# A change to a kernel

A Trainium2 kernel in raw Bass. Each change is traced through the code before it is run; then its result is given, and at the end why.

## The inputs

From the reference program:

~~~python
D_MODEL = 1024
BATCH = 1
SEQ = 128
DEPTH = 1
DEC_BATCH = 1
DEC_SEQ = 256
PAST_LEN = 128
GRID_W = 64
D_MIX = D_MODEL
D_RNN = D_MIX // 2
D_FOURIER = D_MIX - D_RNN
RNN_HEADS = 8
RNN_HEAD_DIM = D_RNN // RNN_HEADS
CONV_W = 4
CONV_LEFT = 2
RG_C = 8.0
FOURIER_GROUPS = 4
FOURIER_GROUP_DIM = D_FOURIER // FOURIER_GROUPS
D_IN = 2 * D_RNN + D_FOURIER
N_GROUPS = 4
EXPERTS_PER_GROUP = 4
N_EXPERTS = N_GROUPS * EXPERTS_PER_GROUP
TOP_K = 2
D_EXPERT = D_MODEL // 2
ALPHA = (2.0 * DEPTH) ** 0.25
BETA = (8.0 * DEPTH) ** -0.25
LN_EPS = 1e-5
N_MOD = 6
kernel_name = "hybrid_rglru_fnet_hmoe_flow_step"
~~~

The reference program's inputs, by name, type and shape:

~~~text
x_prompt: float32 [1, 128, 1024]
x_sample: float32 [1, 256, 1024]
state_rglru: float32 [1, 1, 2, 512]
c: float32 [1, 1024]
c_ctx: float32 [1024]
ln_in_g: float32 [1024]
ln_in_b: float32 [1024]
w_ada: float32 [1, 1024, 6144]
b_ada: float32 [1, 6144]
w_in: float32 [1, 1024, 1536]
conv_w: float32 [1, 4, 512]
conv_b: float32 [1, 512]
rg_wa: float32 [1, 2, 8, 64, 64]
rg_ba: float32 [1, 2, 512]
rg_wi: float32 [1, 2, 8, 64, 64]
rg_bi: float32 [1, 2, 512]
rg_lam: float32 [1, 2, 512]
fn_w: float32 [1, 4, 128, 128]
fn_b: float32 [1, 512]
w_out: float32 [1, 1024, 1024]
ln1_g: float32 [1, 1024]
ln1_b: float32 [1, 1024]
router_g_w: float32 [1, 1024, 4]
router_g_b: float32 [1, 4]
router_e_w: float32 [1, 1024, 16]
router_e_b: float32 [1, 16]
ex_w_gate: float32 [1, 16, 1024, 512]
ex_w_up: float32 [1, 16, 1024, 512]
ex_w_down: float32 [1, 16, 512, 1024]
ln2_g: float32 [1, 1024]
ln2_b: float32 [1, 1024]
~~~

## The kernel

This version passes the check below. Parts that the changes do not touch are left out, as marked.

~~~python
from contextlib import ExitStack
import numpy as np
import concourse.bass as bass
from concourse import mybir
F32 = mybir.dt.float32
F32R = mybir.dt.float32r
BF16 = mybir.dt.bfloat16
I32 = mybir.dt.int32
ALU = mybir.AluOpType
ACT = mybir.ActivationFunctionType
AX = mybir.AxisListType
P = 128
D = 1024
KD = D // P
SEQ = 128
LAT = 256
TOK = SEQ + LAT
NT = TOK // P
# ... lines 19 to 21 left out
NE = 16
# ... lines 23 to 37 left out
NP1 = 17
HALF = P // 2
# ... lines 40 to 46 stand in the diff
G2_AT = NE - 3
WROW_AT = 4
C_ID = 0
C_COD16 = 128
C_COD4 = C_COD16 + 16
C_SUM = C_COD4 + 4
# ... lines 53 to 59 stand in the diff
NDFT = F_TRI + 2 * P
A_C, A_CTX, A_BADA, A_LNG, A_LNB, A_CW, A_CB, A_L1G, A_L1B, NA = 0, 8, 16, 64, 72, 80, 96, 100, 108, 116
B_BA, B_BI, B_LAM, B_ST, B_FB, NB = 0, 8, 16, 24, 32, 36
SH1, SC1, G1, SH2, SC2, G2 = range(6)
def constants():
    c = np.zeros((P, NCONST), np.float32)
    c[:, C_ID:C_ID + P] = np.eye(P)
    c[:, C_IOTA:C_IOTA + NSLOT] = np.arange(NSLOT)
    c[:, C_COD16:C_COD16 + NE] = NE - np.arange(NE)
    c[:, C_COD4:C_COD4 + NG] = NG - np.arange(NG)
    c[:, C_ROW] = np.arange(P) % HALF
# ... lines 71 to 76 stand in the diff
        c[q::32, C_LG + q] = 1
    def dft(n):
        a = 2 * np.pi * (np.outer(np.arange(n), np.arange(n)) % n) / n
        return np.cos(a) / np.sqrt(n), np.sin(a) / np.sqrt(n)
# ... lines 81 to 94 left out
def build(nc, t):
    ctx = ExitStack()
    with ctx:
        def sem(name):
            return ctx.enter_context(nc.semaphore(name))
        def at(name, off, shape, dt=F32):
            return nc.alloc_sbuf_tensor_at(name, shape, dt, offset=off)
# ... lines 102 to 105 left out
        xn = at("xn", o, [P, NT, D])
        o += NT * D * 4
        place = [o]
        def keep(name, shape, dt=F32):
            n = int(np.prod(shape[1:])) * (2 if dt == BF16 else 4)
            n = (n + 31) // 32 * 32
            place[0] += n
            return at(name, place[0] - n, shape, dt)
        cst = keep("cst", [P, NCONST])
# ... lines 115 to 120 stand in the diff
        cond = keep("cond", [P, KD, 2])
        cond32 = keep("cond32", [P, KD, 38])
        cmod = keep("cmod", [P, 2, KD, 2])
        bga = keep("bga", [P, 16])
        spl = keep("spl", [P, 6, 8])
        stat = keep("stat", [P, NT, 16])
        stin = keep("stin", [P, 16])
        small = keep("small", [P, 8])
        pw = keep("pw", [P, 2, NT])
# ... lines 130 to 140 left out
        rt = keep("rt", [P, 8, NT, NE])
        rs = keep("rs", [P, 12, NT])
        seltmp = at("seltmp", router0, [P, TOK])
        A0 = place[0]
# ... lines 145 to 160 stand in the diff
        xs = [at("xs0", A0 + 26624, [P, KD, CAP]), at("xs1", A0 + 30720, [P, KD, CAP])]
        sg = at("sg", A0 + 34816, [P, FE])
        hid = at("hid", A0 + 36864, [P, FE])
        hTs = at("hTs", A0 + 38912, [P, KF, CAP])
# ... lines 165 to 185 left out
        fnw = at("fnw", o, [P, FG, P]); o += FG * P * 4
        hfb = at("hfb", o, [P, 2, W]); o += 2 * W * 4
# ... lines 188 to 194 stand in the diff
        o += max(3 * 4 * W * 4, 2 * D * 4)
        xc = at("xc", o, [P, CR, W]); o += CR * W * 4
        xpad = at("xpad", o, [P, CR, XW + 1])
        fold = at("fold", o, [P, FG, TOK]); o += CR * (XW + 1) * 4
# ... lines 199 to 205 left out
        PS = ctx.enter_context(nc.psum_tensor("PS", [P, 8, 512], F32))
        s = {n: sem(n) for n in (
# ... lines 208 to 218 stand in the diff
            "g2_ps g2_sb fin_done wrow_ps wrow_sb wsum_a wsum_b p_ps z_done "
# ... lines 220 to 225 stand in the diff
        def need(eng, name, value):
            if isinstance(value, int) and value <= 0:
                return
            eng.wait_ge(s[name], value)
# ... lines 230 to 247 left out
        ADA_GROUPS = [(0,), (1,), (2, 3), (4, 5), (6, 7, 8, 9), (10, 11)]
# ... lines 249 to 269 left out
        def tokens_of(eng, e):
            return eng.value_load(cnt[0:1, 1 + e:2 + e], min_val=0, max_val=TOK)
# ... lines 272 to 293 left out
        def _(sp):
            for i in range(NT):
                tokens = t["x_prompt"][0] if i == 0 else t["x_sample"][0, (i - 1) * P:i * P]
                sp.dma_start(xn[:, i, :], tokens).then_inc(x_in[i], 16)
                if i > 0:
                    sp.dma_start(pos[:, i - 1, :], t["pos"][(i - 1) * P:i * P]).then_inc(pos_in[i - 1], 16)
            for u, (src, c0) in enumerate(p1_units):
                if u >= RING:
                    sp.wait_ge(s["p1_used"], used_before.get(u, u + 1 - RING))
# ... lines 303 to 332 left out
            for i in range(NT):
                sp.wait_ge(s["fin_done"], i + 1)
                dst = t["y_prompt"][0] if i == 0 else t["y_sample"][0, (i - 1) * P:i * P]
# ... lines 336 to 338 left out
        def _(act):
# ... lines 340 to 344 left out
            def link(ins):
                n_step[0] += 1
                ins.then_inc(s["act_step"], 1)
                act.wait_ge(s["act_step"], n_step[0])
# ... lines 349 to 359 left out
            def ada_rows(g):
                act.wait_ge(s["p1_used"], ADA_COUNT[ADA_GROUPS[g][-1]])
                need(act, "modT_ps", g)
                act.copy(mrow[:, :], PS[:, ADA_BANK[g], :]).then_inc(s["mrow_sb"], 1)
# ... lines 364 to 400 left out
            for w in range(12):
                if w in GATE_WITHIN:
                    gate(GATE_WITHIN[w])
                if w % 4 == 3:
                    act.wait_ge(s["p1_used"], 5 + w // 4)
# ... lines 406 to 409 left out
                if w < 4:
                    act.copy(xpad[:, c, 2:2 + W], src).then_inc(s["win_sb"], 1)
                elif w < 8:
                    act.copy(xf[:, c, :], src).then_inc(s["win_sb"], 1)
                else:
                    act.copy(gr[:, c, :], src).then_inc(s["win_sb"], 1)
# ... lines 416 to 419 left out
                if w == 8:
                    act.wait_ge(s["maps_ps"], 1)
                    act.copy(maps[:, :, :], PS[:, 6:8, :]).then_inc(s["maps_sb"], 1)
            def z_copy(g):
                act.wait_ge(s["z_ps"], g + 1)
                if g >= 2:
                    act.wait_ge(s["f_ps"], g - 1)
                act.copy(Z[:, g % 2, :], PS[:, 6 + g % 2, 0:TOK]).then_inc(s["z_sb"], 1)
# ... lines 428 to 430 left out
            for r, n in enumerate(("ln_in_g", "ln_in_b")):
# ... lines 432 to 437 stand in the diff
            ada_rows(4)
            act.wait_ge(s["yr_done"], CR)
            act.wait_ge(s["row_ps"], 1)
            act.wait_ge(s["modT_ps"], 5)
            act.copy(mrow[0:KD, 0:2 * P], PS[0:KD, 6, 0:2 * P]).then_inc(s["row_sb"], 1)
            act.wait_ge(s["row_sb"], 1)
# ... lines 444 to 448 left out
            act.wait_ge(s["row_ps"], 2)
            act.copy(mrow[0:KD, :], PS[0:KD, 6, :]).then_inc(s["row_sb"], 1)
            act.wait_ge(s["row_sb"], 2)
            act.dma_start(t["row_scratch"][2:6].rearrange("r (k n) -> k r n", n=P),
                          mrow[0:KD, :].rearrange("k (r n) -> k r n", n=P)).then_inc(s["mod2_out"], 16)
            act.wait_ge(s["yf_sb"], FG)
# ... lines 455 to 459 left out
            for k, n in enumerate(("ln1_g", "ln1_b")):
                act.dma_start(rows[:, 6 + k, :], t[n].partition_broadcast(P)).then_inc(s["ln1_in"], 16)
            root(NT)
            def h2_copies(i):
# ... lines 464 to 489 stand in the diff
            act.activation(rt[:, 6, :, 0:NG], rt[:, 5, :, 0:NG], ACT.Exp).then_inc(s["pos_pool"], 1)
            act.activation(rs[:, 5, :], rs[:, 4, :], ACT.Exp).then_inc(s["pos_pool"], 1)
            counts = {}
            def x_in(e):
# ... lines 494 to 505 stand in the diff
                    act.copy(dst[:, 0:KD // 2, 0:HALF], xTa[:, :, bass.ds(off, HALF)])
                    act.copy(dst[:, KD // 2:, 0:HALF], xTb[:, :, bass.ds(off, HALF)]).then_inc(s["xs_ready"], 1)
                def many():
# ... lines 509 to 531 stand in the diff
                fork(act, counts[e],
                     lambda: act.activation(sg[:, 0:FE // 2], PS[:, 0, 0:FE // 2], ACT.Tanh, scale=0.5)
                     .then_inc(s["sg_done"], 1),
                     lambda: act.activation(sg[:, :], PS[:, 0, :], ACT.Tanh, scale=0.5).then_inc(s["sg_done"], 1))
            def hid_out(e):
# ... lines 537 to 539 left out
                fork(act, counts[e],
                     lambda: act.copy(hTs[:, 0:2, :], PS[:, 2, 0:2 * P].rearrange("p (c n) -> p c n", n=P))
                     .then_inc(s["hts_done"], 1),
                     lambda: act.copy(hTs[:, :, :], PS[:, 2, :].rearrange("p (c n) -> p c n", n=P))
                     .then_inc(s["hts_done"], 1))
            def y_out(e):
                used(act, unit(e, 2))
# ... lines 547 to 554 stand in the diff
                if e < LAST - 1:
                    fork(act, counts[e],
                         lambda: act.copy(dst[:, 0:512], PS[:, 3, :]).then_inc(s["yh_done"], 1),
                         lambda: act.copy(dst[:, :], both).then_inc(s["yh_done"], 1))
                    return
                act.wait_ge(s["wsum_b"], e - LAST + 2)
                w = wl[:, e % 2:e % 2 + 1]
# ... lines 562 to 569 stand in the diff
                act.wait_ge(s["g2_ps"], n + 1)
                act.copy(g2r[:, n // 2, (n % 2) * 512:(n % 2 + 1) * 512], PS[:, 7, :]).then_inc(s["g2_sb"], 1)
            for e in range(NE):
# ... lines 573 to 576 left out
                if e in (WROW_AT, WROW_AT + 1):
                    act.wait_ge(s["wrow_ps"], e - WROW_AT + 1)
                    act.copy(wrow[:, e - WROW_AT, :], PS[:, 7, 0:TOK]).then_inc(s["wrow_sb"], 1)
# ... lines 580 to 590 left out
            def again(k, pb, e):
# ... lines 592 to 594 left out
                act.copy(xs[0][:, KD // 2:, :], xTb[:, :, bass.ds(off, CAP)]).then_inc(s["ov_xs"], 1)
# ... lines 596 to 598 left out
                act.copy(hTs[:, :, :], PS[:, 2, :].rearrange("p (c n) -> p c n", n=P)).then_inc(s["ov_hts"], 1)
                act.wait_ge(s["ov_y"], k + 1)
                act.copy(yh[:, :], PS[:, 3:5, :].rearrange("p a n -> p (a n)")).then_inc(s["ov_yh"], 1)
            def moments(i):
                act.wait_ge(s["z_done"], i + 1)
                need(act, "mom_sq", i)
                act.activation(gsum[:, :], y12[:, i, :], ACT.Copy, accum_out=stat[:, i, 0:1]).then_inc(s["mom_sum"], 1)
                act.wait_ge(s["mom_sum"], i + 1)
                act.activation(stat[:, i, 1:2], stat[:, i, 0:1], ACT.Copy, scale=-1.0 / D).then_inc(s["mom_mean"], 1)
# ... lines 608 to 622 left out
        def _(dve):
# ... lines 624 to 628 left out
            def link(ins):
                step(ins)
                dve.wait_ge(s["dve_step"], n_step[0])
# ... lines 632 to 640 left out
            def token_var(i):
                dve.wait_ge(x_in[i], 16)
# ... lines 643 to 683 left out
            def mod_out(n):
                c0 = ADA[n][0] * KD + 4 * ADA[n][1]
                g = GROUP_OF[n]
                b0, size, m = ada_base(g), len(ADA_GROUPS[g]), n - ADA_GROUPS[g][0]
                dve.wait_ge(s["modT_ps"], max(g + 1, 2))
                dve.tensor_tensor(modT[:, c0:c0 + 4, :],
                                  PS[:, 7, b0:b0 + 8 * size].rearrange("p (n g s) -> p n g s", g=size, s=2)[:, :, m, :],
                                  cols[:, A_BADA + c0:A_BADA + c0 + 4].unsqueeze(2).broadcast_to([P, 4, 2]),
                                  ALU.add).then_inc(s["mod_sb"], 1)
            def modulate(hf):
# ... lines 694 to 706 left out
                for k in range(k0, k0 + 4):
                    for q, (c0, n) in enumerate(SEG):
                        last = dve.tensor_scalar(hT[:, k, c0:c0 + n], hT[:, k, c0:c0 + n], cmod[:, 0, k, q:q + 1],
# ... lines 710 to 728 left out
            def folds():
# ... lines 730 to 741 left out
                dve.nop().then_inc(s["fold_done"], 1)
# ... lines 743 to 748 left out
            def fourier_out(g):
                dve.wait_ge(s["f_ps"], g + 1)
                dve.tensor_scalar(yfs[:, g, :], PS[:, g, 0:TOK], cols[:, NA + B_FB + g:NA + B_FB + g + 1], None,
                                  ALU.add).then_inc(s["yf_sb"], 1)
            for b in range(2):
# ... lines 754 to 769 left out
                for it in range(4 * b, 4 * b + 4):
# ... lines 771 to 783 left out
                    dve.tensor_copy(stin[:, 4 * d + c:4 * d + c + 1], hfb[:, d, edge:edge + 1]).then_inc(s["state_done"], 1)
# ... lines 785 to 788 left out
                    dve.wait_ge(s["state_done"], it + 1)
                    if b:
                        fourier_out(it - 4)
            dve.wait_ge(s["p1_used"], 7)
            dve.wait_ge(s["gelu_th"], 1)
            for c in range(CR):
# ... lines 795 to 800 left out
                dve.nop().then_inc(s["yr_done"], 1)
# ... lines 802 to 807 stand in the diff
            sc2 = modT[:, SC2 * KD:SC2 * KD + KD, :]
            sh2 = modT[:, SH2 * KD:SH2 * KD + KD, :]
            g1col = cols[:, A_L1G:A_L1G + KD].unsqueeze(2).broadcast_to([P, KD, 2])
# ... lines 811 to 814 left out
            dve.tensor_tensor(sc2, sc2, g1col, ALU.mult).then_inc(s["mod2_done"], 1)
            dve.wait_ge(s["lnin_in"], 32)
            for i in range(NT):
                link(dve.tensor_tensor(xn[:, i, :], xn[:, i, :], lnin[:, 0, :], ALU.mult))
# ... lines 819 to 828 stand in the diff
                if i < NT - 1:
                    dve.wait_ge(s["mix_ps"], i + 1)
                    link(dve.tensor_tensor(m, mixed, rows[:, 1 if i else 0, :], ALU.mult))
                    link(dve.scalar_tensor_tensor(out=x, in0=x, scalar=ALPHA, in1=m, op0=ALU.mult, op1=ALU.add))
                    norm_var(x, stat[:, i, :])
                else:
                    for h in range(2):
                        to = slice(512 * h, 512 * (h + 1))
                        dve.wait_ge(s["p1_used"], 14 + h)
# ... lines 838 to 848 left out
                step(dve.scalar_tensor_tensor(out=m, in0=x, scalar=stat[:, i, 12:13], in1=rows[:, 2 + q, :],
                                              op0=ALU.subtract, op1=ALU.mult))
# ... lines 851 to 860 stand in the diff
                                   rb[:, :].unsqueeze(1).broadcast_to([P, NT, 20]), ALU.add))
# ... lines 862 to 864 left out
            def first_max(x, n, code, oh, mx, tmp):
                link(dve.tensor_reduce(mx, x, AX.X, ALU.max))
                link(dve.tensor_tensor(tmp, x, wide(mx, n), ALU.is_equal))
                cd = cst[:, code:code + n].unsqueeze(1).broadcast_to([P, NT, n])
# ... lines 869 to 876 stand in the diff
            marks = og.unsqueeze(3).broadcast_to([P, NT, NG, EPG])
# ... lines 878 to 887 left out
            dve.tensor_tensor(rs[:, 4, :], rs[:, 2, :], rs[:, 1, :], ALU.subtract).then_inc(s["assign_done"], 1)
# ... lines 889 to 895 stand in the diff
            step(dve.tensor_tensor(rt[:, 4], place_ps, oh2, ALU.mult))
            step(dve.tensor_copy(totoff[:, :, :], PS[:, 1, NT * NE:(NT + 2) * NE].rearrange("p (a e) -> p a e", e=NE)))
            dve.wait_ge(s["dve_step"], n_step[0] - 1)
            step(dve.tensor_reduce(pw[:, 0, :], rt[:, 3], AX.X, ALU.add))
# ... lines 900 to 928 stand in the diff
            step(dve.tensor_copy(cnt[:, 1:1 + NE], tot))
            for pb in range(PASSES):
                step(dve.tensor_scalar(cnt[:, 1 + NE + pb * NE:1 + NE + (pb + 1) * NE], off, float(pb * CAP),
# ... lines 932 to 937 stand in the diff
                link(dve.scalar_tensor_tensor(out=io[:, q, :], in0=tot, scalar=row, in1=io[:, q, :], op0=ALU.is_gt,
                                              op1=ALU.mult))
                dve.tensor_scalar(io[:, q, :], io[:, q, :], -1.0, None, ALU.add).then_inc(s["io_done"], 1)
# ... lines 941 to 948 left out
            dve.tensor_tensor(comb[:, :, :], rt[:, 3], rt[:, 4], ALU.add).then_inc(s["comb_done"], 1)
            counts = {}
# ... lines 951 to 968 left out
                                                      op0=ALU.mult, op1=ALU.mult).then_inc(s["hid_done"], 1))
            def choose(e):
                if e == 0:
# ... lines 972 to 978 stand in the diff
                    dve.wait_ge(s["wrow_sb"], 2)
# ... lines 980 to 987 left out
                def rows_of(q):
# ... lines 989 to 993 left out
                    dve.scalar_tensor_tensor(out=selT[e % 2][:, :], in0=Prow[:, 1, :], scalar=io[:, q, e:e + 1],
                                             in1=seltmp[:, :], op0=ALU.is_equal, op1=ALU.add).then_inc(s["selT_done"], 1)
                fork(dve, counts[e], lambda: rows_of(0), lambda: rows_of(1))
            def y_low(e):
# ... lines 998 to 1000 left out
                if e >= LAST - 1:
                    w = wl[:, e % 2:e % 2 + 1]
                    fork(dve, counts[e],
                         lambda: dve.scalar_tensor_tensor(out=low[:, 0:512], in0=PS[:, yb, :], scalar=w,
                                                          in1=high[:, 0:512].bitcast(F32), op0=ALU.mult,
                                                          op1=ALU.subtract).then_inc(s["yl_done"], 1),
                         lambda: dve.scalar_tensor_tensor(out=low[:, :], in0=PS[:, yb:yb + 2, :].rearrange("p a n -> p (a n)"),
                                                          scalar=w, in1=high[:, :].bitcast(F32), op0=ALU.mult,
                                                          op1=ALU.subtract).then_inc(s["yl_done"], 1))
                    return
                fork(dve, counts[e],
                     lambda: dve.tensor_tensor(low[:, 0:512], PS[:, 3, :], high[:, 0:512].bitcast(F32), ALU.subtract)
                     .then_inc(s["yl_done"], 1),
                     lambda: dve.tensor_tensor(low[:, :], PS[:, 3:5, :].rearrange("p a n -> p (a n)"),
                                               high[:, :].bitcast(F32), ALU.subtract).then_inc(s["yl_done"], 1))
# ... lines 1016 to 1051 left out
            def again(k, pb, e):
# ... lines 1053 to 1062 left out
                dve.scalar_tensor_tensor(out=selT[0][:, :], in0=Prow[:, 1, :], scalar=row,
                                         in1=seltmp[:, :], op0=ALU.is_equal, op1=ALU.add).then_inc(s["ov_sel"], 1)
                dve.wait_ge(s["ov_yh"], k + 1)
                dve.tensor_tensor(yl[:, :], PS[:, 3:5, :].rearrange("p a n -> p (a n)"),
                                  yh[:, :].bitcast(F32), ALU.subtract).then_inc(s["ov_yl"], 1)
# ... lines 1068 to 1086 left out
            def variance(i):
                st = stat[:, i, :]
                dve.wait_ge(s["mom_sq"], i + 1)
                dve.tensor_scalar(st[:, 13:14], st[:, 2:3], 1.0 / D, LN_EPS, ALU.mult, ALU.add).then_inc(s["var_done"], 1)
# ... lines 1091 to 1118 left out
        def _(pool):
            n_step = [0]
            def link(ins):
                n_step[0] += 1
                ins.then_inc(s["pool_step"], 1)
                pool.wait_ge(s["pool_step"], n_step[0])
# ... lines 1125 to 1139 left out
            pool.memset(wr[:, :, NG + NE:], 0.0).then_inc(s["wr_zero"], 1)
            pool.dma_start(wr[:, :, 0:NG], t["router_g_w"][0].rearrange("(k p) n -> p k n", p=P)).then_inc(s["rtr_in"], 16)
            pool.dma_start(wr[:, :, NG:NG + NE], t["router_e_w"][0].rearrange("(k p) n -> p k n", p=P)).then_inc(s["rtr_in"], 16)
            pool.dma_start(rb[:, 0:NG], t["router_g_b"].partition_broadcast(P)).then_inc(s["rtr_in"], 16)
# ... lines 1144 to 1160 stand in the diff
            pe.wait_ge(s["const_in"], 16)
            pe.wait_ge(s["rowA_in"], 16)
            pe.transpose(PS[:, 0, 0:NA], rowA[0:NA, :], cst[0:NA, C_ID:C_ID + NA])
            pe.wait_ge(s["rowB_in"], 16)
            pe.transpose(PS[:, 0, NA:NA + NB], rowB[0:NB, :], cst[0:NB, C_ID:C_ID + NB]).then_inc(s["cols_ps"], 1)
            def ada_sums(n, u):
# ... lines 1167 to 1169 left out
                first, last, m = ADA_GROUPS[g][0], ADA_GROUPS[g][-1], n - ADA_GROUPS[g][0]
# ... lines 1171 to 1178 left out
                mm.then_inc(s["p1_used"], 1)
# ... lines 1180 to 1216 left out
            def project(w, ks):
# ... lines 1218 to 1232 left out
                if ks[-1] == KD - 1:
                    mm.then_inc(s["p1_used" if w % 4 == 3 else "win_ps"], 1)
            def chan_maps():
# ... lines 1236 to 1241 left out
                mm.then_inc(s["maps_ps"], 1)
            def chan_dft(g):
                if g == 0:
                    pe.wait_ge(s["maps_sb"], 1)
                    pe.wait_ge(s["fold_done"], 1)
                if g >= 2:
                    pe.wait_ge(s["z_sb"], g - 1)
# ... lines 1249 to 1255 left out
                pe.matmul(PS[:, b, 2 * P:3 * P], nyq[:, g, HALF:], co, start=False, stop=True).then_inc(s["z_ps"], 1)
            def pos_dft(g):
                pe.wait_ge(s["z_sb"], g + 1)
# ... lines 1259 to 1263 left out
                mm.then_inc(s["f_ps"], 1)
# ... lines 1265 to 1284 left out
            for g in range(FG):
                pos_dft(g)
# ... lines 1287 to 1292 stand in the diff
            for i in range(NT):
# ... lines 1294 to 1299 stand in the diff
                            pe.wait_ge(s["yr_done"], c + 1)
                        mm = pe.matmul(PS[:, 2 * i + h, :], x,
                                       unit3(ring[(14 + h) % RING])[:, c, :], start=(n == 0), stop=(n == KD - 1))
                        if n == KD - 1 and i == NT - 1:
                            mm.then_inc(s["p1_used"], 1)
                        elif n == KD - 1 and h == 1:
                            mm.then_inc(s["mix_ps"], 1)
                        if n == 3 and (i, h) == (0, 0):
# ... lines 1308 to 1310 left out
                            mm.then_inc(s["row_ps"], 1)
                            ada_cols(4)
                        if n == KD - 1 and (i, h) == (0, 0):
                            pe.wait_ge(s["mod2_done"], 1)
                            pe.wait_ge(s["row_sb"], 1)
                            for m, (j, q) in enumerate(((SH2, 0), (SH2, 1), (SC2, 0), (SC2, 1))):
                                mm = pe.transpose(PS[0:KD, 6, m * P:(m + 1) * P], modT[:, j * KD:(j + 1) * KD, q], ident)
                            mm.then_inc(s["row_ps"], 1)
            def h2_cols(i):
                pe.wait_ge(s["h2_done"], i + 1)
                for k in range(KD):
                    mm = pe.transpose(PS[:, 2 * i + k // 4, (k % 4) * P:(k % 4 + 1) * P], tts[i][:, k * P:(k + 1) * P], ident)
                mm.then_inc(s["h2T_ps"], 1)
            def logit_parts(i):
                pe.wait_ge(s["h2T_sb"], i + 1)
# ... lines 1326 to 1329 left out
                mm.then_inc(s["lgp_ps"], 1)
            def logits(i):
                pe.wait_ge(s["lgp_sb"], i + 1)
                return pe.matmul(PS[:, 0, 20 * i:20 * i + 20], mrow[:, i * P:(i + 1) * P], cst[:, C_LG:C_LG + 20],
                                 start=True, stop=True)
            pe.wait_ge(s["row_sb"], 2)
# ... lines 1336 to 1338 left out
            pe.wait_ge(s["wr_zero"], 1)
# ... lines 1340 to 1342 left out
            logits(1)
# ... lines 1344 to 1351 stand in the diff
            pe.wait_ge(s["tri_done"], 1)
            pe.wait_ge(s["assign_done"], 2)
            for i in range(NT + 2):
# ... lines 1355 to 1358 left out
                if i < NT:
                    for j in range(NT):
# ... lines 1361 to 1393 stand in the diff
                if j == 0:
                    counts[e] = tokens_of(pe, e)
                    need(pe, "silu_done", e)
# ... lines 1397 to 1402 stand in the diff
                    for k in range(KD):
# ... lines 1404 to 1411 left out
                fork(pe, counts[e], few, many)
            def turn(e):
                pe.wait_ge(s["hid_done"], e + 1)
                need(pe, "hts_done", e)
                if e == 0:
                    pe.wait_ge(s["prow_sb"], 1)
                def tiles(n):
                    for c in range(n):
                        mm = pe.transpose(PS[:, 2, c * P:(c + 1) * P], hid[:, c * P:(c + 1) * P], ident)
                    mm.then_inc(s["ht_ps"], 1)
                fork(pe, counts[e], lambda: tiles(2), lambda: tiles(4))
# ... lines 1423 to 1482 left out
            def weight_row(q):
                if q:
                    pe.wait_ge(s["wrow_sb"], q)
                pe.wait_ge(s["comb_done"], 1)
# ... lines 1487 to 1490 left out
            def g2_row(n):
# ... lines 1492 to 1494 left out
                for k in range(KF):
                    mm = pe.matmul(PS[:, 7, k * P:(k + 1) * P],
                                   modT[:, G2 * KD + 4 * (n % 2) + k, n // 2:n // 2 + 1].broadcast_to([P, P]), ident,
                                   start=True, stop=True)
# ... lines 1499 to 1505 stand in the diff
                    combine(e - 1, 0)
# ... lines 1507 to 1567 left out
def kernel(**inputs):
# ... lines 1569 to 1581 left out
    t = {n: nc.dram_tensor("in_" + n, a.shape, mybir.dt.from_np(a.dtype), kind="ExternalInput").ap()
         for n, a in arrays.items()}
    outs = {"y_prompt": (1, SEQ, D), "y_sample": (1, LAT, D), "new_state": (8, P)}
# ... lines 1585 to 1590 stand in the diff
~~~

## The check

Each version is built for the chip and then run in the instruction-level simulator with its race detector on. The run must end, and the outputs must be finite and agree with the reference within bounds. A version can fail by a data race, a semaphore race, a deadlock, NaN or inf, wrong values, a read of memory that it has not written, or a refusal by the build. The simulator fills memory that was never written with NaN and refuses most reads of bytes that still belong to an earlier tile.

## Change 1, to the kernel above

~~~diff
--- before.py
+++ after.py
@@ -40,7 +40,7 @@
 CAP = P
 PASSES = TOK // CAP
 NSLOT = 2 * TOK
-HS = NSLOT // 2
+ST = NSLOT // P
 XCOL = NSLOT + CAP
 NU = 3 * NE
 LAST = NE - 1
@@ -53,7 +53,8 @@
 C_LG = C_SUM + 2
 C_ROW = C_LG + NG + NE
 C_SEG = C_ROW + 4
-C_IOTA = C_SEG + 3 * NE
+C_TOK = C_SEG + 3 * NE
+C_IOTA = C_TOK + NT
 NCONST = C_IOTA + NSLOT
 F_CH, F_CTX, F_LAT = 0, 256, 384
 F_TRI = F_LAT + 2 * LAT
@@ -71,6 +72,8 @@
     for pb in range(PASSES):
         c[:, C_ROW + 1 + pb] = np.arange(P) + pb * CAP
     c[:, C_SEG:C_SEG + 3 * NE] = (np.arange(3 * NE) % NE != 0)
+    for i in range(NT):
+        c[:, C_TOK + i] = np.arange(P) + i * P - TOK // 2
     for q in range(2):
         c[q::32, C_SUM + q] = 1
     for q in range(NG + NE):
@@ -115,6 +118,8 @@
         tri_ones = keep("tri_ones", [P, 2, P], BF16)
         marks16 = keep("marks16", [P, NT, NE], BF16)
         before16 = keep("before16", [P, NT, NE], BF16)
+        tok16 = keep("tok16", [P, NT], BF16)
+        slot_tok = keep("slot_tok", [P, ST], I32)
         modT = keep("modT", [P, 6 * KD, 2])
         mrow = keep("mrow", [P, 512])
         cols = keep("cols", [P, NA + NB])
@@ -145,16 +150,15 @@
         tts3 = at("tts3", A0 + 6144, [P, NT, D])
         tts = [tts3[:, i, :] for i in range(NT)]
         h2T = at("h2T", A0 + 18432, [P, KD, TOK])
-        h2H = at("h2H", A0 + 30720, [P, NT, D], F32R)
-        h2L = at("h2L", A0 + 43008, [P, NT, D], F32R)
+        xg = [at(f"xg{n}", A0 + 30720 + n * D * 4, [P, D]) for n in range(ST)]
         B0 = A0 + 39296
         rows0 = A0 + 55296
         wrow = cst[:, C_IOTA:C_IOTA + NSLOT].rearrange("p (q n) -> p q n", q=2)
         end = rows0 + 8 * D * 4
         assert end <= base + nc.sbuf_bytes_remaining
-        sel = at("sel", A0, [P, NT, NSLOT], F32R)
+        sel = at("sel", A0, [P, 2, NT, NSLOT], BF16)
+        strow = at("strow", A0, [P, P])
         Prow = at("Prow", A0 + 9216, [P, 2, TOK])
-        selA = at("selA", A0 + 26624, [P, 2, HS])
         xTa = at("xTa", A0 + 12288, [P, KD // 2, XCOL])
         xTb = at("xTb", rows0, [P, KD // 2, XCOL])
         assert 12288 + KD // 2 * XCOL * 4 <= 26624 and KD // 2 * XCOL * 4 <= 16384
@@ -188,7 +192,6 @@
         nyq = at("nyq", o, [P, FG, HALF + P]); o += FG * (HALF + P) * 4
         assert o <= end
         rows = at("rows", rows0, [P, 8, D])
-        strow = at("strow", rows0 + 4 * D * 4, [P, P])
         o = A0
         gtmp = at("gtmp", o, [P, 3, 4, W])
         pos = at("pos", o, [P, 2, D])
@@ -208,11 +211,11 @@
             "const_in iota_in rowA_in rowB_in lnin_in wbd_in smallw_in ln1_in ln2_in rtr_in cols_ps "
             "cols_sb cond_done zeroed ln_xhat xT_ps xT_sb mrow_sb modT_ps mod_sb h_done win_ps win_sb "
             "conv_done gate_ps gate_act rec_v mult_done q_done ta_done sq_done scan_done gelu_t gelu_th "
-            "gelu_done yr_done maps_ps maps_sb fold_done z_ps z_sb f_ps yf_sb row_ps row_sb mix_ps x1n "
+            "gelu_done yr_done maps_ps maps_sb fold_done z_ps z_sb f_ps yf_sb row_ps row_sb mix_ps "
             "g1_out g1_in mod2_out sc2_in sh2_in "
-            "x1_done h2_done mod2_done h2hi h2lo h2T_ps h2T_sb lg_ps assign_done rank_ps route_done "
+            "x1_done h2_done h2_out mod2_done h2T_ps h2T_sb lg_ps assign_done rank_ps route_done "
             "pos_pool p1_used state_done st_ps st_row st_out tri_done dve_step act_step pool_step "
-            "pw_done selA_done sel_done prow_ps prow_sb disp_ps disp_sb tail0 lgp_ps lgp_sb wr_zero io_done comb_done "
+            "pw_done sel_done tok_done idx_ps idx_sb prow_ps prow_sb xg_ps xg_sb tail0 lgp_ps lgp_sb wr_zero io_done comb_done "
             "unit_used xs_ready sg_done silu_done hid_done ht_ps hts_done yh_done yl_done selA2 selT_done "
             "c_ps acc_done main_done ov_in ov_xs ov_g ov_u ov_sg ov_silu ov_hid ov_ht ov_hts ov_y ov_yh "
             "ov_yl ov_selA ov_sel ov_c ov_part ov_acc "
@@ -220,6 +223,7 @@
             "out_done var_done root_done mom_sum mom_mean mom_sq").split()}
         pos_in = [sem(f"pos_in{i}") for i in range(NT - 1)]
         x_in = [sem(f"x_in{i}") for i in range(NT)]
+        xg_in = [sem(f"xg_in{n}") for n in range(ST)]
         ring_in = [sem(f"ring_in{k}") for k in range(SLOTS)]
         def unit3(buf, n=512):
             return buf[:, :].rearrange("p (k n) -> p k n", n=n)
@@ -432,6 +436,7 @@
                 act.dma_start(lnin[:, r, :], t[n + "_row"].partition_broadcast(P)).then_inc(s["lnin_in"], 16)
             act.wait_ge(s["smallw_in"], 32)
             act.copy(tri_ones[:, :, :], dft[:, F_TRI:].rearrange("p (a n) -> p a n", n=P)).then_inc(s["tri_done"], 1)
+            act.copy(tok16[:, :], cst[:, C_TOK:C_TOK + NT]).then_inc(s["tok_done"], 1)
             ada_rows(3)
             act.wait_ge(s["gelu_t"], CR)
             act.activation(xf[:, :, :], xf[:, :, :], ACT.Tanh, scale=float(np.sqrt(2 / np.pi))).then_inc(s["gelu_th"], 1)
@@ -464,26 +469,24 @@
                 act.wait_ge(s["h2T_ps"], i + 1)
                 act.copy(h2T[:, :, i * P:(i + 1) * P], PS[:, 2 * i:2 * i + 2, :].rearrange("p a (k n) -> p (a k) n", n=P))\
                     .then_inc(s["h2T_sb"], 1)
-            def h2_high(i):
+            def h2_store(i):
                 act.wait_ge(s["h2_done"], i + 1)
-                if i == 0:
-                    act.wait_ge(s["p1_used"], 15)
-                act.copy(h2H[:, i, :], tts[i]).then_inc(s["h2hi"], 1)
+                act.dma_start(t["h2_rows"][i * P:(i + 1) * P], tts[i]).then_inc(s["h2_out"], 16)
             def logit_copies(i):
                 act.wait_ge(s["lgp_ps"], i + 1)
                 act.copy(mrow[:, i * P:(i + 1) * P], PS[:, 6 + i % 2, i * P:(i + 1) * P]).then_inc(s["lgp_sb"], 1)
             root(NT + 1)
+            h2_store(0)
             h2_copies(0)
             h2_copies(1)
             act.wait_ge(s["modT_ps"], 5)
             logit_copies(0)
             logit_copies(1)
+            h2_store(1)
             root(NT + 2)
-            h2_high(0)
-            h2_high(1)
+            h2_store(2)
             h2_copies(2)
             logit_copies(2)
-            h2_high(2)
             act.wait_ge(s["lg_ps"], 1)
             ada_rows(5)
             act.wait_ge(s["assign_done"], 1)
@@ -494,12 +497,9 @@
                 n = counts[e] = tokens_of(act, e)
                 off = act.value_load(cnt[0:1, 1 + NE + e:2 + NE + e], min_val=0, max_val=NSLOT)
                 dst = xs[e % 2]
-                if e == 0:
-                    act.wait_ge(s["disp_sb"], KD)
-                    act.wait_ge(s["sel_done"], 2 * NT)
+                if e == 1:
+                    act.wait_ge(s["xg_sb"], ST)
                     act.wait_ge(s["tail0"], 1)
-                if e == 1:
-                    act.wait_ge(s["disp_sb"], 2 * KD)
                 if e >= 2:
                     used(act, unit(e - 2, 1))
                 def few():
@@ -509,23 +509,18 @@
                     act.copy(dst[:, 0:KD // 2, :], xTa[:, :, bass.ds(off, CAP)])
                     act.copy(dst[:, KD // 2:, :], xTb[:, :, bass.ds(off, CAP)]).then_inc(s["xs_ready"], 1)
                 fork(act, n, few, many)
-            def x_out(n):
-                h, k = n // KD, n % KD
-                act.wait_ge(s["disp_ps"], n + 1)
-                dst = (xTa if k < KD // 2 else xTb)[:, k % (KD // 2), h * HS:(h + 1) * HS]
-                act.copy(dst, PS[:, 4 + n % 4, 0:HS]).then_inc(s["disp_sb"], 1)
-            act.wait_ge(s["route_done"], 1)
-            for n in range(KD):
+            def rows_in(n):
+                b = 4 + 2 * (n % 2)
+                act.wait_ge(s["xg_ps"], n + 1)
                 if n == 0:
-                    act.wait_ge(s["h2lo"], NT)
-                    act.wait_ge(s["lg_ps"], 1)
-                x_out(n)
+                    act.copy(xs[0][:, :, :], PS[:, b:b + 2, :].rearrange("p a (k n) -> p (a k) n", n=P)).then_inc(s["xs_ready"], 1)
+                act.copy(xTa[:, :, n * P:(n + 1) * P], PS[:, b, :].rearrange("p (k n) -> p k n", n=P))
+                act.copy(xTb[:, :, n * P:(n + 1) * P], PS[:, b + 1, :].rearrange("p (k n) -> p k n", n=P)).then_inc(s["xg_sb"], 1)
+            act.wait_ge(s["h2_out"], 16 * NT)
             act.wait_ge(s["prow_ps"], 1)
             act.copy(Prow[:, :, :], PS[:, 2:4, 0:TOK]).then_inc(s["prow_sb"], 1)
-            for n in range(KD, 2 * KD):
-                if n == KD + 1:
-                    x_in(0)
-                x_out(n)
+            for n in range(3):
+                rows_in(n)
             def gate_tanh(e):
                 used(act, unit(e, 0))
                 need(act, "hid_done", e)
@@ -547,8 +542,6 @@
                 if e < LAST:
                     need(act, "c_ps", NT * e)
                 need(act, "yl_done", e)
-                if e == 0:
-                    act.wait_ge(s["disp_sb"], 2 * KD)
                 dst = y_parts(e)[0]
                 yb = y_bank(e)
                 both = PS[:, yb:yb + 2, :].rearrange("p a n -> p (a n)")
@@ -562,8 +555,12 @@
                 fork(act, counts[e],
                      lambda: act.activation(dst[:, 0:512], PS[:, yb, :], ACT.Copy, scale=w).then_inc(s["yh_done"], 1),
                      lambda: act.activation(dst[:, :], both, ACT.Copy, scale=w).then_inc(s["yh_done"], 1))
+            act.wait_ge(s["route_done"], 1)
+            counts[0] = tokens_of(act, 0)
+            gate_tanh(0)
+            for n in range(3, ST):
+                rows_in(n)
             x_in(1)
-            gate_tanh(0)
             def g2_copy(n):
                 if n == 0:
                     used(act, unit(NE - 2, 0))
@@ -802,6 +799,8 @@
                 if c == 1:
                     mod_out(4)
                     mod_out(5)
+            dve.wait_ge(s["st_ps"], 1)
+            dve.tensor_copy(strow[0:8, :], PS[0:8, 5, 0:P]).then_inc(s["st_row"], 1)
             for n in range(6, 10):
                 mod_out(n)
             dve.wait_ge(s["mod_sb"], 10)
@@ -819,10 +818,14 @@
                 step(dve.tensor_tensor(xn[:, i, :], xn[:, i, :], lnin[:, 1, :], ALU.add))
             dve.wait_ge(s["g1_in"], 16)
             dve.wait_ge(s["dve_step"], n_step[0])
-            def low_part(i):
-                dve.wait_ge(s["h2hi"], i + 1)
-                dve.wait_ge(s["h2_done"], i + 1)
-                dve.tensor_tensor(h2L[:, i, :], tts[i], h2H[:, i, :].bitcast(F32), ALU.subtract).then_inc(s["h2lo"], 1)
+            def x1_rows(i):
+                x = xn[:, i, :]
+                if i == 0:
+                    dve.wait_ge(s["ln1_in"], 32)
+                link(dve.scalar_tensor_tensor(out=x, in0=x, scalar=stat[:, i, 12:13], in1=rows[:, 6, :],
+                                              op0=ALU.subtract, op1=ALU.mult))
+                dve.scalar_tensor_tensor(out=x, in0=x, scalar=stat[:, i, 13:14], in1=rows[:, 7, :],
+                                         op0=ALU.mult, op1=ALU.add).then_inc(s["x1_done"], 1)
             for i in range(NT):
                 x, m = xn[:, i, :], tts[i]
                 mixed = PS[:, 2 * i:2 * i + 2, :].rearrange("p a n -> p (a n)")
@@ -851,10 +854,7 @@
                 norm_root(stat[:, i, :])
                 dve.scalar_tensor_tensor(out=m, in0=m, scalar=stat[:, i, 13:14], in1=rows[:, 4 + q, :],
                                          op0=ALU.mult, op1=ALU.add).then_inc(s["h2_done"], 1)
-                dve.tensor_scalar(x, x, stat[:, i, 12:13], stat[:, i, 13:14], ALU.subtract, ALU.mult)\
-                    .then_inc(s["x1n"], 1)
-            low_part(0)
-            low_part(1)
+            x1_rows(0)
             dve.wait_ge(s["lg_ps"], 1)
             dve.wait_ge(s["rtr_in"], 64)
             link(dve.tensor_tensor(lg[:, :, :], PS[:, 0, 0:NT * 20].rearrange("p (i n) -> p i n", n=20),
@@ -869,8 +869,6 @@
                 link(dve.tensor_tensor(tmp, tmp, cd, ALU.mult))
                 link(dve.tensor_reduce(rs[:, 11, :], tmp, AX.X, ALU.max))
                 link(dve.tensor_tensor(oh, cd, wide(rs[:, 11, :], n), ALU.is_equal))
-            dve.wait_ge(s["st_ps"], 1)
-            dve.tensor_copy(strow[0:8, :], PS[0:8, 2, 128:256]).then_inc(s["st_row"], 1)
             og, oh1, oh2, asg = rt[:, 0, :, 0:NG], rt[:, 1], rt[:, 2], marks16[:, :, :]
             first_max(gl, NG, C_COD4, og, rs[:, 0, :], rt[:, 4, :, 0:NG])
             link(dve.tensor_tensor(rt[:, 5, :, 0:NG], gl, wide(rs[:, 0, :], NG), ALU.subtract))
@@ -889,7 +887,6 @@
             link(dve.tensor_tensor_scan(rt[:, 3].rearrange("p i e -> p (i e)"), cst[:, C_SEG:C_SEG + NT * NE],
                                         rt[:, 4].rearrange("p i e -> p (i e)"), 0.0, ALU.mult, ALU.add))
             dve.tensor_tensor(before16[:, :, :], rt[:, 3], rt[:, 4], ALU.subtract).then_inc(s["assign_done"], 1)
-            low_part(2)
             dve.wait_ge(s["rank_ps"], 1)
             place_ps = PS[:, 1, 0:NT * NE].rearrange("p (i e) -> p i e", e=NE)
             step(dve.tensor_tensor(rt[:, 3], place_ps, oh1, ALU.mult))
@@ -900,29 +897,25 @@
             step(dve.tensor_reduce(pw[:, 1, :], rt[:, 4], AX.X, ALU.add))
             dve.wait_ge(s["dve_step"], n_step[0])
             dve.nop().then_inc(s["pw_done"], 1)
-            def pick(m):
-                h, i = m // NT, m % NT
-                need(dve, "sel_done", m - 1)
-                dve.tensor_scalar(selA[:, m % 2, :], cst[:, C_IOTA + h * HS:C_IOTA + (h + 1) * HS], pw[:, 0, i:i + 1],
-                                  None, ALU.is_equal).then_inc(s["selA_done"], 1)
-            def pick2(m):
-                h, i = m // NT, m % NT
-                dve.wait_ge(s["selA_done"], m + 1)
-                if m == 0:
-                    dve.wait_ge(s["h2lo"], NT)
-                    dve.wait_ge(s["h2T_ps"], NT)
-                dve.scalar_tensor_tensor(out=sel[:, i, h * HS:(h + 1) * HS], in0=cst[:, C_IOTA + h * HS:C_IOTA + (h + 1) * HS],
-                                         scalar=pw[:, 1, i:i + 1], in1=selA[:, m % 2, :], op0=ALU.is_equal, op1=ALU.add)\
-                    .then_inc(s["sel_done"], 1)
+            def pick(n):
+                to = slice(n * P, (n + 1) * P)
+                for q in range(2):
+                    for i in range(NT):
+                        last = dve.tensor_scalar(sel[:, q, i, to], cst[:, C_IOTA + n * P:C_IOTA + (n + 1) * P],
+                                                 pw[:, q, i:i + 1], None, ALU.is_equal)
+                last.then_inc(s["sel_done"], 1)
+            def token_of_slot(n):
+                dve.wait_ge(s["idx_ps"], n + 1)
+                dve.tensor_scalar(slot_tok[:, n:n + 1], PS[:, 1, 256 + n:257 + n], float(TOK // 2), None, ALU.add)\
+                    .then_inc(s["idx_sb"], 1)
             dve.wait_ge(s["iota_in"], 16)
+            dve.wait_ge(s["h2_out"], 16 * NT)
+            dve.wait_ge(s["st_out"], 16)
             pick(0)
-            for m in range(1, 2 * NT):
-                pick(m)
-                pick2(m - 1)
-                if m == NT:
-                    for n in range(10, 12):
-                        mod_out(n)
-            pick2(2 * NT - 1)
+            for n in range(10, 12):
+                mod_out(n)
+            token_of_slot(0)
+            pick(1)
             tot, off = totoff[:, 0, :], totoff[:, 1, :]
             link(dve.tensor_reduce(small[:, 0:1], tot, AX.X, ALU.max))
             step(dve.tensor_copy(cnt[:, 0:1], small[:, 0:1]))
@@ -932,6 +925,14 @@
                                        float(NSLOT), ALU.add, ALU.min))
             dve.wait_ge(s["dve_step"], n_step[0])
             dve.nop().then_inc(s["route_done"], 1)
+            token_of_slot(1)
+            for n in (2, 4):
+                pick(n)
+                pick(n + 1)
+                token_of_slot(n)
+                token_of_slot(n + 1)
+            x1_rows(1)
+            x1_rows(2)
             for q in range(1 + PASSES):
                 row = cst[:, C_ROW + q:C_ROW + q + 1]
                 link(dve.tensor_scalar(io[:, q, :], off, row, 1.0, ALU.add, ALU.add))
@@ -972,7 +973,7 @@
                     dve.wait_ge(s["io_done"], 1 + PASSES)
                     dve.wait_ge(s["prow_sb"], 1)
                     dve.wait_ge(s["comb_done"], 1)
-                    dve.wait_ge(s["disp_sb"], 2 * KD)
+                    dve.wait_ge(s["xg_ps"], ST)
                 need(dve, "selT_done", e)
                 need(dve, "c_ps", NT * (e - 1))
                 if e == LAST - 1:
@@ -1144,17 +1145,15 @@
             pool.dma_start(rb[:, NG:], t["router_e_b"].partition_broadcast(P)).then_inc(s["rtr_in"], 16)
             pool.wait_ge(s["st_row"], 1)
             pool.dma_start(t["new_state"], strow[0:2 * CR, :]).then_inc(s["st_out"], 16)
-            pool.wait_ge(s["st_out"], 16)
             pool.wait_ge(s["lg_ps"], 1)
-            pool.wait_ge(s["h2lo"], NT)
+            pool.wait_ge(s["h2_out"], 16 * NT)
             pool.memset(xTa[:, :, NSLOT:], 0.0)
             pool.memset(xTb[:, :, NSLOT:], 0.0).then_inc(s["tail0"], 1)
-            pool.wait_ge(s["sel_done"], 2 * NT)
-            pool.wait_ge(s["ln1_in"], 32)
-            for i in range(NT):
-                pool.wait_ge(s["x1n"], i + 1)
-                link(pool.tensor_tensor(xn[:, i, :], xn[:, i, :], rows[:, 6, :], ALU.mult))
-                pool.tensor_tensor(xn[:, i, :], xn[:, i, :], rows[:, 7, :], ALU.add).then_inc(s["x1_done"], 1)
+            for n in range(ST):
+                pool.wait_ge(s["idx_sb"], n + 1)
+                pool.indirect_dma_start(xg[n][:, :], None, t["h2_rows"][:, :],
+                                        bass.IndirectOffsetOnAxis(ap=slot_tok[:, n:n + 1], axis=0)).then_inc(xg_in[n], 16)
+            pool.wait_ge(s["st_out"], 16)
         @block.tensor
         def _(pe):
             ident = cst[:, C_ID:C_ID + P]
@@ -1287,6 +1286,8 @@
                 if g + 2 < FG:
                     chan_dft(g + 2)
             ada_cols(3)
+            pe.wait_ge(s["state_done"], 8)
+            pe.transpose(PS[0:8, 5, 0:P], stin[:, 0:8], ident).then_inc(s["st_ps"], 1)
             for n in range(6, 10):
                 ada_sums(n, n + 3)
             pe.wait_ge(s["yf_sb"], FG)
@@ -1294,6 +1295,8 @@
                 for h in range(2):
                     if i == 0:
                         p1_loaded(pe, 13 + h)
+                    if i == NT - 1:
+                        pe.wait_ge(s["st_row"], 1)
                     for n, c in enumerate((4, 5, 6, 7, 0, 1, 2, 3)):
                         x = mixT[:, c, i * P:(i + 1) * P] if c < CR else yfs[:, c - CR, i * P:(i + 1) * P]
                         if h == 0 and i == 0 and c < CR:
@@ -1344,8 +1347,6 @@
             h2_cols(2)
             logit_parts(2)
             logits(2).then_inc(s["lg_ps"], 1)
-            pe.wait_ge(s["state_done"], 8)
-            pe.transpose(PS[0:8, 2, 128:256], stin[:, 0:8], ident).then_inc(s["st_ps"], 1)
             ada_sums(10, 15)
             ada_sums(11, 16)
             ada_cols(5)
@@ -1361,33 +1362,35 @@
                         mm = pe.matmul(PS[:, 1, NE * i:NE * (i + 1)], tri_ones[:, 1, :], before16[:, j, :],
                                        start=False, stop=(j == NT - 1))
             mm.then_inc(s["rank_ps"], 1)
-            def dispatch(n):
-                h, k = n // KD, n % KD
-                if n >= 4:
-                    pe.wait_ge(s["disp_sb"], n - 3)
-                for i in range(NT):
-                    if k == 0:
-                        pe.wait_ge(s["sel_done"], h * NT + i + 1)
-                    for part in (h2H, h2L):
-                        mm = pe.matmul(PS[:, 4 + n % 4, 0:HS], part[:, i, k * P:(k + 1) * P],
-                                       sel[:, i, h * HS:(h + 1) * HS], start=(i == 0 and part is h2H),
-                                       stop=(i == NT - 1 and part is h2L))
-                mm.then_inc(s["disp_ps"], 1)
-            pe.wait_ge(s["h2hi"], NT)
-            pe.wait_ge(s["h2lo"], NT)
-            for n in range(KD):
-                if n == 3:
+            def token_ids(n):
+                pe.wait_ge(s["sel_done"], n + 1)
+                for q in range(2):
+                    for i in range(NT):
+                        mm = pe.matmul(PS[:, 1, 256 + n:257 + n], sel[:, q, i, n * P:(n + 1) * P], tok16[:, i:i + 1],
+                                       start=(q == 0 and i == 0), stop=(q == 1 and i == NT - 1))
+                mm.then_inc(s["idx_ps"], 1)
+            def x_rows(n):
+                pe.wait_ge(xg_in[n], 16)
+                if n == 1:
                     pe.wait_ge(s["mod_sb"], 12)
-                dispatch(n)
+                if n >= 2:
+                    pe.wait_ge(s["xg_sb"], n - 1)
+                for k in range(KD):
+                    mm = pe.transpose(PS[:, 4 + 2 * (n % 2) + k // 4, (k % 4) * P:(k % 4 + 1) * P],
+                                      xg[n][:, k * P:(k + 1) * P], ident)
+                mm.then_inc(s["xg_ps"], 1)
+            pe.wait_ge(s["tok_done"], 1)
+            token_ids(0)
             pe.wait_ge(s["pw_done"], 1)
-            pe.wait_ge(s["st_row"], 1)
             for q in range(2):
                 for i in range(NT):
                     mm = pe.matmul(PS[:, 2 + q, i * P:(i + 1) * P], pw[:, q, i:i + 1].broadcast_to([P, P]), ident,
                                    start=True, stop=True)
             mm.then_inc(s["prow_ps"], 1)
-            for n in range(KD, 2 * KD):
-                dispatch(n)
+            for n in range(1, ST):
+                token_ids(n)
+            x_rows(0)
+            x_rows(1)
             counts = {}
             def project_in(e, j):
                 v = unit(e, j)
@@ -1397,6 +1400,8 @@
                     pe.wait_ge(s["xs_ready"], e + 1)
                 else:
                     need(pe, "hid_done", e)
+                    if e == 0:
+                        pe.wait_ge(s["idx_sb"], ST)
                 loaded(pe, v)
                 w, x = weights(v), xs[e % 2]
                 def few():
@@ -1499,7 +1504,11 @@
                 mm.then_inc(s["g2_ps"], 1)
             pe.wait_ge(s["route_done"], 1)
             project_in(0, 0)
+            x_rows(2)
+            x_rows(3)
             project_in(0, 1)
+            x_rows(4)
+            x_rows(5)
             for e in range(LAST):
                 project_in(e + 1, 0)
                 if e:
@@ -1585,6 +1594,7 @@
     for n, shape in outs.items():
         t[n] = nc.dram_tensor("out_" + n, shape, F32, kind="ExternalOutput").ap()
     t["row_scratch"] = nc.dram_tensor("row_scratch", (6, D), F32, kind="Internal").ap()
+    t["h2_rows"] = nc.dram_tensor("h2_rows", (TOK, D), F32, kind="Internal").ap()
     build(nc, t)
     r = _run(nc, [{"in_" + n: a for n, a in arrays.items()}], core_ids=[0]).results[0]
     return (r["out_y_prompt"], r["out_y_sample"], r["out_new_state"].reshape(1, 1, 2, DR))
~~~

### Trace

1. Hunks in order.
 - Constants: `HS` goes, `ST = 6`, `C_TOK` adds 3 columns holding -192..191.
 - SBUF: new `tok16`, `slot_tok`. `xg[n]` sits at A0+30720+4096n. `sel` becomes BF16 at A0. `strow` moves to A0. `h2H`, `h2L`, `selA` go.
 - Semaphores: `h2_out`, `tok_done`, `idx_*`, `xg_*`, `xg_in[n]` added. `x1n`, `h2hi`, `h2lo`, `disp_*`, `selA_done` removed.
 - ACT: `tok16` copy, `h2_store`, `rows_in`, and a new order around `gate_tanh(0)`.
 - DVE: earlier `strow` copy, `x1_rows`, `pick`, `token_of_slot` (bank 1), `choose` waits `xg_ps`.
 - Pool: the x1 work goes, six indirect gathers come.
 - PE: the state transpose moves to bank 5, `token_ids` writes bank 1 columns 256..261, `x_rows` writes banks 4 to 7.
 - A DRAM tensor `h2_rows` is added.

2. Layout. `sel` takes 2·3·768·2 = 9216 bytes, ending where `Prow` starts. `Prow` ends at 12288, `xTa` at 26624, `xs0` at 30720. `xg[0]` is 30720..34816 (the bytes of `xs1`), `xg[1]` covers `sg` and `hid`, `xg[2]` starts on `hTs`, and `xg[5]` ends at 55296 = rows0. Persistent growth is under 100 bytes.

3. Is `sel` written while `tts[0]` (6144..10240) is still read? DVE waits `h2_out` ≥ 48, so all three stores have landed. PE's transposes of `tts` precede `lg_ps`, which DVE waited on. The removed `h2T_ps` wait is covered by that.

4. `strow` at A0. PE waits `state_done` 8, transposes to bank 5, DVE copies, and Pool stores with `st_out`. DVE waits `st_out` 16 before `pick(0)`, and PE waits `st_row` before the i = 2 mix in banks 4 and 5. `ADA_BANK` and the last `gtmp` users are left out, so those neighbours stay undecided.

5. Token numbers. -192..191 are integers of magnitude at most 256, exact in BF16. `sel` holds 0 or 1, and the PSUM sum is fp32. Adding 192 gives 0..383, written as int32. Six matmuls per n: start on the first, stop on the last. An unfilled slot would give token 192, which is in bounds.

6. Gathers. Pool waits `h2_out` 48 and `idx_sb` n+1, then gathers 128 rows of 4096 bytes. Each gather has its own semaphore, and PE waits for 16. Both the DRAM write-to-read order and the `slot_tok` order hold.

7. `x_rows` and `rows_in`. n = 0 uses banks 4 and 5, n = 1 uses 6 and 7 after `mod_sb` 12. n = 2 waits `xg_sb` 1, which follows the last read of banks 4 and 5. n = 5 waits `xg_sb` 4. `rows_in(0)` also fills `xs[0]` and raises `xs_ready` to 1. `x_in(1)` waits `xg_sb` 6 before `xs1` covers `xg[0]`. `gate_tanh(0)` writes `sg` only after PE used unit 0, which stands behind `x_rows(1)`. The overlays checked here are ordered.

8. Can the queues block each other? PE runs `token_ids(0)`, prow, `token_ids(1..5)`, `x_rows(0)`, `x_rows(1)`. DVE supplies `sel_done` without waiting on `x_rows`. ACT's `rows_in(2)` needs PE past `project_in(0, 0)`, which needs `xs_ready` 1 and `route_done`, both produced earlier. No cycle appears.

9. x1. DVE computes (x − mean)·`rows[6]`, then times rstd plus `rows[7]`, algebraically what Pool gave. `ln1_in` 32 is waited at i = 0. `xTb` covers 14336 bytes from rows0, while rows 6 and 7 start at 24576. `x1_done` reaches 3.

10. Bank 1 against the rank results: `token_ids(0)` needs `sel_done` 1, which follows DVE's waited reads of ranks and totals. Bank 1 against unit (0,1): PE waits `idx_sb` 6 before that projection. Both ends of the bank's new use are guarded.

11. Bank 1 inside the token phase: is each DVE read of one column kept apart from PE's write of the next? n = 0: DVE issues `token_of_slot(0)` and then `pick(1)`. `token_ids(1)` waits `sel_done` 2, raised by `pick(1)` behind that read on the strict FIFO. Closed. n = 1: `token_ids(2)` waits `sel_done` 3, from `pick(2)`, which follows `token_of_slot(1)`. Closed.

12. n = 2 differs. In `for n in (2, 4):` the order is `pick(2)` (`sel_done` 3), `pick(3)` (`sel_done` 4), `token_of_slot(2)`, `token_of_slot(3)`. PE can finish `token_ids(2)` during `pick(3)`, setting `idx_ps` to 3. When `sel_done` becomes 4, PE is free to issue `token_ids(3)`: six matmuls into `PS[:, 1, 259:260]` on all 128 partitions. At the same moment DVE's only wait, `idx_ps` ≥ 3, is already met, so it reads `PS[:, 1, 258:259]`.

13. Does any wait separate the pair? `token_ids` waits only `sel_done`, never `idx_sb`. `token_of_slot(2)` waits for `idx_ps` 3, not 4. Neither engine's queue orders the other. The bytes differ, but the Trainium skill's PSUM page says TensorE writes and VectorE reads of one bank and quadrant collide even at disjoint columns, and that the guard must be by bank. The same pair recurs at n = 4: `sel_done` 6 releases `token_ids(5)` as DVE reads column 260.

14. Timing favours a meeting, since one event releases both sides. The kernel's own `max(g + 1, 2)` wait on `modT_ps`, before DVE reads its columns of bank 7, is consistent with whole-bank guarding.

15. Weighing. Values, address ranges, DRAM order, overlays and queue order hold where printed. The unordered bank 1 accesses at n = 2/3, then 4/5, are the first fault met. The forecast is a PSUM bank conflict reported as a race; the remaining doubt is whether disjoint columns of one bank are reported.

Verdict before the run: it fails with a data race (chance of passing: 36 in 100).

### Result

The version failed with a data race.

~~~text
PsumBankConflict: PSUM bank conflict (core 0): PE WRITE(PS) and the earlier DVE READ(PS) both use PSUM bank 1, partitions 0-31, and nothing orders them: the earlier instruction is DVE instruction #297 and engine PE is only synchronized with DVE instructions through #296.
Prior Instruction I-2250 : DVE TensorScalarPtr wait:S[idx_ps]>=3 out=[dt.int32@slot_tok_61_set+2:[[6, 128], [1, 1]]] in=[dt.float32@PS_set+770:[[4096, 128], [1, 1]], 192] op0=AluOpType.add reverse0=False op1=AluOpType.bypass reverse1=False apply_transpose=False is_tensor_scalar_addr=False is_scalar_tensor_tensor=False is_tensor_tensor_scan=False negate_second_output=False  update:S[idx_sb]++1
Current Instruction I-3998 :  PE Matmult wait:S[sel_done]>=4 out=[dt.float32@PS_set+771:[[4096, 128], [1, 1]]] in=[dt.bfloat16@tok16_60_set:[[3, 128], [1, 1]], dt.bfloat16@sel_95_set+384:[[4608, 128], [1, 128]]] start_tensor_calc=True stop_tensor_calc=False tile_size=(128, 128) tile_position=(0, 0) 
~~~

## Trying a fix

Steps 12 and 13 found this fault. I-2250, DVE #297, is `token_of_slot(2)`: `idx_ps`>=3, offset 770 = 512 + 258. I-3998 opens `token_ids(3)`: `sel_done`>=4, offset 771. PE needs `idx_sb`; one wait per column also covers the pair 4/5.

~~~diff
--- before.py
+++ after.py
@@ -1365,4 +1365,5 @@
             def token_ids(n):
                 pe.wait_ge(s["sel_done"], n + 1)
+                need(pe, "idx_sb", n)
                 for q in range(2):
                     for i in range(NT):
~~~

Before column n is written, PE waits for the completed DVE read of column n - 1, so the bank 1 accesses alternate. No cycle follows: `token_of_slot(n - 1)` needs only `token_ids(n - 1)`, already issued, and the picks wait for no later PE work. `idx_sb` rises on DVE alone, so its counts stay ordered. The remaining risk is a later fault in the overlays of `xg`, or in left-out users of those bytes, that this stop hid. Chance of passing: 83 in 100.

The patched version passed the check.

The patched version passed, so the race is gone and no later fault showed; it was not run on a chip. The patch cures the fault. The added wait binds at n = 3 and 5, where it orders PE's matmuls behind DVE's read of the previous column; at 1, 2 and 4 `sel_done` already implies it. Issuing `token_of_slot(n)` before `pick(n + 1)` in the loop would be another place.

## Why change 1 failed

The deciding rule is that PSUM accesses by two engines to one bank and 32-partition quadrant must be ordered, whatever their addresses; the message applies it and the Trainium skill's PSUM page states it. Before the change PE filled bank 1 with ranks and totals in one go and DVE read them behind `rank_ps`, so no later column was written beside a read.

A chip would be exposed too: the page measures a TensorE write against a VectorE read on one bank and quadrant, disjoint columns included, as `PSUM_COLLISION` with wrong data read. Here one event, the end of `pick(3)`, can release both sides; whether they overlap in a given execution is not run.

The trace in hindsight. The forecast before the failing run was right. Steps 12 and 13 decided it, and both hold. The result settles step 15's doubt whether disjoint columns of one bank are reported: they are. The second pair of step 13, `token_of_slot(4)` against `token_ids(5)`, is the same fault by the printed order, though the failing run stopped before it; the patched version orders it by the same wait. Step 4 left the neighbours of `strow` and bank 5 undecided because their lines are left out; the patch leaves those lines as they were, and the patched version's run reports no fault there. Step 14 rested on an inference from the `modT_ps` wait.

To carry over. When one engine fills successive columns of a PSUM bank while another drains them, check that each write that shares a quadrant with the previous column's read is ordered after that read, or that read after the write, by the later one's own wait or through another one, and that each write is ordered after its own input. Reordering the producer loop, as in `pick(n)`, `pick(n + 1)` before the reads, can remove an order that the first columns had from the DVE queue.
